# A change to a kernel

A Trainium2 kernel in raw Bass. Each change is traced through the code before it is run; then its result is given, and at the end why.

## The inputs

From the reference program:

~~~python
D_MODEL = 1024
BATCH = 1
SEQ = 256
DEPTH = 1
MIX_WIDTH = D_MODEL
CONV_CH = MIX_WIDTH // 2
RWKV_CH = MIX_WIDTH - CONV_CH
RWKV_HEAD = 64
RWKV_HEADS = RWKV_CH // RWKV_HEAD
CONV_WIDTH = 31
LORA_W = 64
LORA_A = 64
LORA_G = 128
RWKV_PROJ = 3 * RWKV_CH + LORA_W + LORA_A + LORA_G
IN_PROJ = 2 * CONV_CH + RWKV_PROJ
RWKV_SPLITS = [RWKV_CH, 2 * RWKV_CH, 3 * RWKV_CH, 3 * RWKV_CH + LORA_W, 3 * RWKV_CH + LORA_W + LORA_A]
PEER_HEADS = 8
PEER_NKEYS = 128
PEER_EXPERTS = PEER_NKEYS * PEER_NKEYS
PEER_DQ = 256
PEER_TOPK = 16
PEER_CHUNK = 128
RMS_EPS = 1e-6
LN_EPS = 1e-5
GN_EPS = 64e-5
F32 = jnp.float32
HEAD_DIM = 128
DSA_HEADS = 4
MOBA_HEADS = 4
IDX_HEADS = 8
IDX_DIM = 64
DSA_TOPK_MAX = 256
MOBA_BLOCK = 256
MOBA_TOPK = 3
D_FF = -(-8 * D_MODEL // 768) * 256
ROPE_THETA = 10000.0
EPS = 1e-6
NEG = -1e30
DSA_Q_BLOCK = 128
MOBA_Q_BLOCK = 32
DSA_W = DSA_HEADS * HEAD_DIM
MOBA_W = MOBA_HEADS * HEAD_DIM
IN_W = sum(IN_SIZES)
N_MOD = 6
def setup_inputs(seed=0):
    out = dict(first_inputs(seed))
    for name, value in second_inputs(seed + 1).items():
        if name != "x":
            out[name + "_2"] = value
    return out
def setup_inputs(seed=0):
    import zlib
    import numpy as np
    out = dict(_drawn_inputs(seed))
    spreads = {}
    factors = {'norm_mix_g': 4.509,
     'conv_dw_b': 5.268,
     'conv_ln_w': 6.759,
     'conv_ln_b': 6.914,
     'rwkv_w2': 2.905,
     'rwkv_a0': 4.147,
     'rwkv_k_k': 3.416,
     'rwkv_k_a': 3.591,
     'rwkv_gn_w': 7.424,
     'rwkv_gn_b': 7.369,
     'norm_ffn_g': 8.0,
     'g_mix_norm_2': 5.077,
     'g_ffn_norm_2': 4.07,
     'g_q_dsa_2': 8.0,
     'g_k_dsa_2': 8.0,
     'g_q_moba_2': 8.0,
     'g_k_moba_2': 8.0}
    for name, (base, spread) in spreads.items():
        noise = np.random.default_rng([zlib.crc32(name.encode()), seed]).standard_normal(out[name].shape)
        drawn = base * np.exp(spread * noise) if base else spread * noise
        out[name] = __import__('jax').numpy.asarray(drawn.astype(out[name].dtype))
    for name, factor in factors.items():
        out[name] = (out[name] * factor).astype(out[name].dtype)
    return out
~~~

## The kernel

This version passes the check below. Parts that the changes do not touch are left out, as marked.

~~~python
from contextlib import ExitStack
import numpy as np
import concourse.bass as bass
from concourse import mybir
ALU = mybir.AluOpType
ACT = mybir.ActivationFunctionType
F32 = mybir.dt.float32
U32 = mybir.dt.uint32
F32R = mybir.dt.float32r
AX_X = mybir.AxisListType.X
P = 128
D = 1024
KT = D // P
T = 256
# ... lines 15 to 19 left out
C = 64
NC = T // C
# ... lines 22 to 50 left out
SLOTS = {}
# ... lines 52 to 95 left out
def build(nc, xT_in, vecs_in, consts_in, slots_in, experts_in, out):
    with ExitStack() as ctx:
        def sb(name, shape, dt=F32):
            return ctx.enter_context(nc.sbuf_tensor(name, shape, dt))
        def sem(name):
            return ctx.enter_context(nc.semaphore(name))
        psum = [ctx.enter_context(nc.psum_tensor(f"bank{i}", [P, 512], F32)) for i in range(8)]
        ring_at = -(-nc.sbuf_base // 32) * 32
        ring = sb("ring", [P, RING, SLOT])
        xT = sb("xT", [P, KT, T])
        uT = sb("uT", [P, KT, T])
# ... lines 107 to 109 left out
        mod1 = sb("mod1", [P, 48])
        mod2 = sb("mod2", [P, 48])
        gain = sb("gain", [P, 4, KT])
        csil = sb("csil", [P, 2, KT])
        rstd = sb("rstd", [P, T])
        epsc = sb("epsc", [P, 4])
# ... lines 116 to 133 left out
        def vcol(name, j=0, n=1):
            return vec[:, VCOL[name] + j:VCOL[name] + j + n]
        ident, ones, bones = cst("ident"), cst("ones"), cst("bones")
        slot_loaded = [sem(f"slot_loaded{i}") for i in range(RING)]
        slot_used = [sem(f"slot_used{i}") for i in range(RING)]
# ... lines 139 to 149 left out
        def after(name, part=None):
# ... lines 151 to 155 left out
        class Chain:
            def __init__(self, eng, s):
                self.eng, self.s, self.n = eng, s, 0
# ... lines 159 to 161 left out
        seq_v, seq_a, seq_g = sem("seq_v"), sem("seq_a"), sem("seq_g")
# ... lines 163 to 169 left out
        GV += [(1, SLOTS["mod2"][0] + i) for i in range(12)]
        gv_row, gv_out, gv_col = sem("gv_row"), sem("gv_out"), sem("gv_col")
        mrow = area(ARENA - 512, 512)
        def pe_mod_row(pe, q):
# ... lines 174 to 177 left out
            for k in range(KT):
                ins = pe.matmul(psum[5 + q % 2][0:1, :], csil[:, which, k:k + 1], slot(n)[:, k, :],
                                start=(k == 0), stop=(k == KT - 1))
# ... lines 181 to 188 left out
        def act_mod_row(act, q):
            act.wait_ge(gv_row, q + 1)
            act.sem_inc(slot_used[GV[q][1] % RING], 1)
            if q:
                act.wait_ge(gv_col, q)
            act.copy(mrow[0:1, :], psum[5 + q % 2][0:1, :]).then_inc(gv_out, 1)
        def pe_mod(pe, first, last):
            for q in range(first, last):
                pe_mod_row(pe, q)
                if q > first:
                    pe_mod_cols(pe, q - 1)
            pe_mod_cols(pe, last - 1)
        c_ready, in_ready = sem("c_ready"), sem("in_ready")
        with nc.Block() as block:
            @block.sync
            def _(sp):
                sp.dma_start(vec[:], vecs_in).then_inc(in_ready, 16)
                load_slots(sp, 0, 2)
                sp.dma_start(con[:], consts_in).then_inc(in_ready, 16)
                sp.dma_start(xT[:], xT_in).then_inc(in_ready, 16)
                load_slots(sp, 2, after("ada"))
            @block.scalar
            def _(act):
                act.wait_ge(in_ready, 48)
                act.activation(csil[:, 0, :], vcol("c", 0, 8), ACT.Silu).then_inc(c_ready, 1)
                act.activation(csil[:, 1, :], vcol("c_2", 0, 8), ACT.Silu).then_inc(c_ready, 1)
                for q in range(4):
                    act_mod_row(act, q)
            @block.tensor
            def _(pe):
                pe.wait_ge(c_ready, 2)
                pe_mod(pe, 0, 4)
            @block.vector
            def _(dve):
                v = chain("v", dve, seq_v)
                for j, e in enumerate((RMS_EPS, LN_EPS, GN_EPS, 1.0)):
                    v(dve.memset(epsc[:, j:j + 1], e))
                dve.wait_ge(in_ready, 48)
                dve.wait_ge(gv_col, 4)
                v(dve.tensor_tensor(mod1[:, 0:16], psum[7][:, 0:16], vcol("ada_b", 0, 16), ALU.add))
# ... lines 229 to 235 stand in the diff
            act.wait_ge(s, value)
            return act.activation(dst, dst, ACT.Exp, scale=-0.5)
        def act_squares(act, ready):
            for k in range(KT):
                ready(k)
                act.activation(uT[:, k, :], xT[:, k, :], ACT.Square).then_inc(nm_sq, 1)
        def pe_sum_squares(pe):
            for k in range(KT):
# ... lines 244 to 280 stand in the diff
        xs = area(3598, NPROJ, T)
        ypad = area(7182, CT, TAPS - 1 + T)
        split_hi, split_lo, split_xhi, split_xlo = (sem("split_" + x) for x in ("hi", "lo", "xhi", "xlo"))
        class Split:
            count = xcount = 0
            def __init__(self, pieces, kts, x, at, mm, buffers=6, x_split=None):
# ... lines 287 to 292 left out
                if x_split:
                    self.xh, self.xl = x_split
                else:
                    n = x.shape[1]
                    self.xh = area(at, n, T, rounded=True)
                    self.xl = area(at + n * T, n, T, rounded=True)
# ... lines 299 to 307 stand in the diff
                    dve.tensor_tensor(self.xl[:, k:k + 2], self.x[:, k:k + 2], self.xh[:, k:k + 2],
                                      ALU.subtract).then_inc(split_xlo, 1)
            def act_hi(self, act, i):
                if i < len(self.pieces):
                    wait_slot(act, self.pieces[i][0])
                    if i >= self.buffers:
                        act.wait_ge(self.mm, self.pieces[i - self.buffers][3] + 1)
                    act.copy(self.hi[:, i % self.buffers], self.weights(i)).then_inc(split_hi, 1)
            def dve_lo(self, dve, i):
                if i < len(self.pieces):
                    dve.wait_ge(split_hi, self.base + i + 1)
                    dve.tensor_tensor(self.weights(i, True), self.weights(i), self.hi[:, i % self.buffers],
                                      ALU.subtract).then_inc(split_lo, 1)
            def act_start(self, act):
                self.act_hi(act, 0)
                self.act_x(act)
                for i in range(1, LEAD):
                    self.act_hi(act, i)
            def dve_start(self, dve):
                self.dve_lo(dve, 0)
                self.dve_x(dve)
                for i in range(1, LEAD):
                    self.dve_lo(dve, i)
            def pe_products(self, pe, i, dst, first_x=0, wait_x=True):
                pe.wait_ge(split_lo, self.base + i + 1)
                hi, lo = self.hi[:, i % self.buffers], self.weights(i, True)
                for k in range(self.kts):
                    if wait_x and k % 2 == 0:
                        pe.wait_ge(split_xlo, self.xbase + (first_x + k) // 2 + 1)
                    xh, xl = self.xh[:, first_x + k, :], self.xl[:, first_x + k, :]
                    pe.matmul(dst, hi[:, k, :], xh, start=(k == 0), stop=False)
                    pe.matmul(dst, hi[:, k, :], xl, start=False, stop=False)
                    ins = pe.matmul(dst, lo[:, k, :], xh, start=False, stop=(k == self.kts - 1))
                return ins
        LEAD = 3
        in_mm, in_ev, in_zero, in_glu = sem("in_mm"), sem("in_ev"), sem("in_zero"), sem("in_glu")
# ... lines 344 to 346 left out
        cv_acc, cv_sq, cv_mm, cv_sd, cv_out = (sem(f"cv_{x}") for x in ("acc", "sq", "mm", "sd", "out"))
        SPLIT = 8
        win = Split([(SLOTS["w_in"][0] + s, 512, col, i) for i, (s, col) in enumerate(w_in_tiles[:SPLIT])],
                    KT, uT, 10496, in_mm)
        with nc.Block() as block:
            @block.sync
            def _(sp):
                load_slots(sp, after("ada"), after("ada2"))
            @block.gpsimd
            def _(pool):
                pool.memset(pB[:, :, 0:1], 0.0).then_inc(in_zero, 1)
                pool.memset(ypad[:, :, 0:TAPS - 1], 0.0).then_inc(in_zero, 1)
            @block.tensor
            def _(pe):
                for i, (s, col) in enumerate(w_in_tiles):
                    if i >= 5:
                        pe.wait_ge(in_ev, i - 4)
                    dst = psum[i % 5][:, 0:T]
                    if i < SPLIT:
                        ins = win.pe_products(pe, i, dst)
                    else:
                        n = SLOTS["w_in"][0] + s
                        if col == 0:
                            wait_slot(pe, n)
# ... lines 371 to 377 stand in the diff
                ins.then_inc(cv_mm, 1)
                pe.wait_ge(cv_sq, 1)
# ... lines 380 to 389 stand in the diff
                    src = psum[i % 5][:, 0:T]
                    if i % 4 == 3 or i == 21:
                        act.sem_inc(slot_used[(s0 + i // 4) % RING], 1)
                    if i < 4:
                        ins = act.copy(ypad[:, i, TAPS - 1:], src)
                    elif i < 8:
                        ins = act.activation(mixT[:, i - 4, :], src, ACT.Sigmoid)
# ... lines 397 to 414 stand in the diff
                for i in range(CT):
                    dve.wait_ge(in_ev, 5 + i)
                    dve.tensor_tensor(ypad[:, i, TAPS - 1:], ypad[:, i, TAPS - 1:], mixT[:, i, :], ALU.mult).then_inc(in_glu, 1)
                for j in range(TAPS):
                    for ct in range(CT):
                        n = j * CT + ct
                        src, wc = ypad[:, ct, j:j + T], vcol("conv_dw_w", n)
                        if j == 0:
                            dve.wait_ge(in_glu, ct + 1)
                            ins = dve.tensor_scalar(mixT[:, ct, :], src, wc, vcol("conv_dw_b", ct), ALU.mult, ALU.add)
# ... lines 425 to 428 left out
                dve.wait_ge(in_ev, 22)
# ... lines 430 to 435 left out
                for ct in range(CT):
                    dve.wait_ge(cv_acc, TAPS * CT + ct + 1)
                    v(dve.scalar_tensor_tensor(mixT[:, ct, :], mixT[:, ct, :], vcol("conv_ln_w", ct), var,
                                               ALU.mult, ALU.mult))
                    dve.tensor_scalar(mixT[:, ct, :], mixT[:, ct, :], vcol("conv_ln_b", ct), None,
# ... lines 441 to 452 left out
        T2, T3, T4 = uT[:, 0:4, :], uT[:, 4:8, :], mixT[:, 4:8, :]
# ... lines 454 to 458 left out
        rw = {x: sem("rw_" + x) for x in ("zero", "xs", "th", "sg", "lora", "sigw", "a", "g", "ld", "L", "D", "sq",
                                          "ss", "nrm", "kap", "bs", "ks", "rs", "rk", "bonus", "gout", "ssmax")}
        with nc.Block() as block:
            @block.sync
            def _(sp):
                load_slots(sp, after("ada2"), after("ada3"))
            @block.gpsimd
            def _(pool):
                g = chain("g", pool, seq_g)
                for b in (BDk, BDb, BDc, BDr, BDv):
                    g(pool.memset(b[0:64, :, :, 1, :], 0.0))
                    g(pool.memset(b[64:128, :, :, 0, :], 0.0))
                pool.memset(dec[:, :, :, 0:1], 1.0).then_inc(rw["zero"], 1)
                pool.wait_ge(rw["xs"], NPROJ)
                for hh in range(2):
                    s = slice(64 * hh, 64 * hh + 64)
                    g(pool.tensor_copy(BDv[s, :, :, hh, :], by_chunk(xs[s, 8:12, :])))
            @block.vector
            def _(dve):
                v = chain("v", dve, seq_v)
                for i in (12, 13, *range(12)):
                    dve.scalar_tensor_tensor(xs[:, i, :], xs[:, i, :], vcol("rwkv_mu", i), pB[:, i, 1:T + 1],
# ... lines 481 to 483 left out
                for ct in range(CT):
                    ins = dve.tensor_scalar(T4[:, ct, :], k[:, ct, :], vcol("rwkv_k_k", ct), None, ALU.mult)
                    v(ins)
                dve.tensor_tensor(bv, T4, T4, ALU.mult).then_inc(rw["sq"], 1)
# ... lines 488 to 508 left out
                dve.wait_ge(rw["D"], 2 * CT)
# ... lines 510 to 523 left out
            def _(act):
# ... lines 525 to 527 left out
                for ct in range(CT):
                    act.wait_ge(rw["lora"], ct // 2 + 1)
                    col = slice((ct % 2) * T, (ct % 2 + 1) * T)
                    act.activation(T0[:, ct, :], psum[ct // 2][:, col], ACT.Sigmoid,
                                   bias=vcol("rwkv_w0", ct)).then_inc(rw["sigw"], 1)
                    act.activation(T1[:, ct, :], psum[2 + ct // 2][:, col], ACT.Sigmoid,
                                   bias=vcol("rwkv_a0", ct)).then_inc(rw["a"], 1)
# ... lines 535 to 544 left out
                for sign in (1, -1):
                    for ct in range(CT):
                        act.wait_ge(rw["L"], ct + 1)
                        if sign < 0:
                            act.wait_ge(rw["D"], ct + 1)
                        act.activation(dec[:, ct, :, 1:] if sign > 0 else by_chunk(T3)[:, ct], by_chunk(T3)[:, ct],
                                       ACT.Exp, scale=float(sign)).then_inc(rw["D"], 1)
# ... lines 552 to 564 left out
            def _(pe):
# ... lines 566 to 588 left out
                pe.wait_ge(rw["sq"], 1)
# ... lines 590 to 621 left out
        sq = area(512, NC, CT, C)
        rc_mm, rc_ev, rc_zero, rc_half, rc_sum, rc_var, rc_sd = (sem(f"rc_{x}") for x in ("mm", "ev", "zero", "half", "sum", "var", "sd"))
        def two(bank, n=P):
# ... lines 625 to 629 left out
        S = Steps
# ... lines 631 to 634 left out
        with nc.Block() as block:
            @block.gpsimd
            def _(pool):
                g = chain("g", pool, seq_g)
                for n in names:
                    if n not in ("tb", "tk"):
                        g(pool.memset(mat[n][0:64, :, C:P], 0.0))
                        g(pool.memset(mat[n][64:128, :, 0:C], 0.0))
                for a in (RP[0][:, :, 0, :], WM[0][:, :, 0, :], RP[1][:, :, 1, :], WM[1][:, :, 1, :]):
                    g(pool.memset(a[0:64, :, C:P], 0.0))
                    g(pool.memset(a[64:128, :, 0:C], 0.0))
                g(pool.memset(Ybd, 0.0))
                pool.memset(Ss, 0.0).then_inc(rc_zero, 1)
# ... lines 648 to 711 left out
            def _(dve):
# ... lines 713 to 716 left out
                for c in range(NC):
# ... lines 718 to 729 left out
                    def copy(k, dst):
                        for h in HALVES:
                            last(dve.tensor_copy(dst[:, tiles(h)], two(begin(k, h))))
# ... lines 733 to 803 left out
                v(dve.tensor_tensor(flat(sq), flat(yn), flat(yn), ALU.mult))
                v(dve.tensor_reduce(vr, flat(sq), AX_X, ALU.add))
# ... lines 806 to 820 left out
                for ct in range(CT):
                    v(dve.tensor_scalar(yT[:, ct, :], yT[:, ct, :], vcol("rwkv_gn_w", ct), vcol("rwkv_gn_b", ct),
# ... lines 823 to 825 left out
                v(dve.tensor_tensor(mod1[:, 16:48], psum[7][:, 16:48], vcol("ada_b", 16, 32), ALU.add))
                v(dve.scalar_tensor_tensor(gain[:, 1, :], mod1[:, 32:40], 1.0, vcol("norm_ffn_g", 0, 8), ALU.add, ALU.mult))
            @block.scalar
            def _(act):
                act.wait_ge(rc_var, 1)
                act.activation(st[:, 2], st[:, 1], ACT.Sqrt).then_inc(rc_sd, 1)
        if STOP == "rwkv":
            return
        def residual_block(tag, name, tiles, rhs, gates, load, at, width=512, kts=KT, buffers=6, x_split=None,
                           squares=True):
            mm, ev = sem(tag + "_mm"), sem(tag + "_ev")
# ... lines 837 to 839 left out
            with nc.Block() as block:
                @block.sync
                def _(sp):
                    load_slots(sp, *load)
                @block.tensor
                def _(pe):
                    for i in range(len(tiles)):
                        sp3.pe_products(pe, i, psum[i][:, 0:T], wait_x=not x_split).then_inc(mm, 1)
                    if squares:
                        pe_sum_squares(pe)
                @block.scalar
                def _(act):
                    sp3.act_hi(act, 0)
                    if not x_split:
                        sp3.act_x(act)
                    for i in range(1, LEAD):
                        sp3.act_hi(act, i)
                    for i in range(len(tiles)):
                        sp3.act_hi(act, i + LEAD)
                        if squares:
                            act.wait_ge(ev, i + 1)
                            act.activation(uT[:, i, :], xT[:, i, :], ACT.Square).then_inc(nm_sq, 1)
                @block.vector
                def _(dve):
                    sp3.dve_lo(dve, 0)
                    if not x_split:
                        sp3.dve_x(dve)
                    for i in range(1, LEAD):
                        sp3.dve_lo(dve, i)
                    for i, (s, _) in enumerate(tiles):
                        sp3.dve_lo(dve, i + LEAD)
                        dve.wait_ge(mm, i + 1)
                        dve.scalar_tensor_tensor(xT[:, i, :], psum[i][:, 0:T], gates[:, i:i + 1], xT[:, i, :],
                                                 ALU.mult, ALU.add).then_inc(ev, 1)
                        if i == len(tiles) - 1 or tiles[i + 1][0] != s:
                            dve.sem_inc(slot_used[(s0 + s) % RING], 1)
        eight = [(i // 4, (i % 4) * P) for i in range(8)]
# ... lines 877 to 883 stand in the diff
        wq_mm, wq_ev, ut_mm = sem("wq_mm"), sem("wq_ev"), sem("ut_mm")
        wq = Split([(SLOTS["w_q"][0] + i // 4, 512, (i % 4) * P, i) for i in range(NHP)], KT, uT, 6144, wq_mm)
        with nc.Block() as block:
            @block.sync
            def _(sp):
# ... lines 889 to 912 stand in the diff
                        act.copy(utok[:, tt, 512 * h:512 * h + 512], psum[4 + 2 * tt + h][:, :])
                s0 = SLOTS["w_q"][0]
                for i in range(NHP):
                    wq.act_hi(act, i + LEAD)
                    act.wait_ge(wq_mm, i + 1)
                    if i % 4 == 3:
                        act.sem_inc(slot_used[(s0 + i // 4) % RING], 1)
                    act.copy(qT[:, i, :], psum[i % 4][:, 0:T]).then_inc(wq_ev, 1)
        top = area(6144, TT, NHP, TOPK)
        topi = area(6656, TT, NHP, TOPK)
        topu = area(7168, TT, NHP, TOPK).bitcast(U32)
        work = area(7680, 8, P)
        keys = area(17000, NHP, NKEYS)
# ... lines 926 to 937 left out
        keys_out, sc_mm, sc_used, tk_ready, tk_best, tk_exp = (sem(x) for x in ("keys_out", "sc_mm", "sc_used", "tk_ready", "tk_best", "tk_exp"))
        with nc.Block() as block:
            @block.sync
            def _(sp):
                load_slots(sp, after("w_q"), after("mod2"))
            @block.tensor
            def _(pe):
                pe.wait_ge(keys_out, 1)
                for g in range(2 * CT):
# ... lines 947 to 954 left out
                    if g in (4, 7):
                        pe_mod(pe, *((12, 14) if g == 4 else (14, 24)))
            @block.vector
            def _(dve):
                v = chain("v", dve, seq_v)
                count = [0]
                def lanes(ops, n):
                    for op in ops:
                        for j in range(n):
                            if op is not ops[0]:
# ... lines 965 to 1008 left out
            def _(act):
                n = SLOTS["keys"][0]
                wait_slot(act, n)
                act.copy(keys, slot(n, NKEYS, NHP)).then_inc(keys_out, 1)
# ... lines 1013 to 1039 left out
        pe_copied = sem("pe_copied")
        row_loaded = [sem(f"row_loaded{j}") for j in range(GRING)]
        staged, pstaged, rows_used, dotted, gelued, diag_ready, z_ready, turn = (
            sem(x) for x in ("staged", "pstaged", "rows_used", "dotted", "gelued", "diag_ready", "z_ready", "turn"))
        px_ev, px_mm, px_out = sem("px_ev"), sem("px_mm"), sem("px_out")
        with nc.Block() as block:
            @block.vector
            def _(dve):
                dve.tensor_copy(prob2, prob.rearrange("p t h k -> p t (h k)"))
                dve.tensor_copy(expert2, expert)
        LOOPS = NSEL // BODY
        with nc.Block() as block:
# ... lines 1052 to 1069 left out
            def _(dve):
# ... lines 1071 to 1078 left out
                for tt in range(TT):
                    with dve.Fori(0, LOOPS) as i:
# ... lines 1081 to 1083 left out
                        for q in range(BODY):
                            dve.wait_ge(row_loaded[q % GRING], i * 32 + (tt * LOOPS * 32 + 16 * (q // GRING + 1)))
                            dve.tensor_tensor_reduce(dump, rows[:, q % GRING, 0:D], utok[:, tt, :], 1.0, 0.0,
# ... lines 1087 to 1092 left out
            def _(act):
                for tt in range(TT):
                    with act.Fori(0, LOOPS) as i:
                        for q in range(BODY):
                            act.wait_ge(dotted, i * BODY + (tt * NSEL + q + 1))
                            act.activation(hgel[:, q:q + 1], hdot[:, q:q + 1], ACT.Gelu).then_inc(gelued, 1)
            @block.tensor
            def _(pe):
# ... lines 1101 to 1104 left out
                for tt in range(TT):
                    with pe.Fori(0, LOOPS) as i:
                        for q in range(BODY):
                            pe.wait_ge(diag_ready, i * BODY + (tt * NSEL + q + 2))
                            for h in range(2):
                                ins = pe.matmul(psum[2 * tt + h][:, :], diag[:, q % DIAGS, :],
                                                rows[:, q % GRING, D + 512 * h:D + 512 * h + 512],
                                                start=False, stop=False, skip_group_check=True)
                            ins.then_inc(rows_used, 1)
        with nc.Block() as block:
            @block.scalar
            def _(act):
                for tt in range(TT):
                    for h in range(2):
                        act.copy(ptok[:, tt, 512 * h:512 * h + 512], psum[2 * tt + h][:, :]).then_inc(px_ev, 1)
                act_squares(act, lambda k: act.wait_ge(px_out, k + 1))
            @block.tensor
            def _(pe):
                pe.wait_ge(px_ev, 2 * TT)
                for b in range(4):
                    for kk in range(2):
                        for tt in range(TT):
                            k = 2 * b + kk
                            ins = pe.transpose(psum[4 + b][:, kk * T + tt * P:kk * T + (tt + 1) * P],
                                               ptok[:, tt, k * P:(k + 1) * P], ident)
                    ins.then_inc(px_mm, 1)
                pe_sum_squares(pe)
            @block.vector
            def _(dve):
                for k in range(KT):
                    dve.wait_ge(px_mm, k // 2 + 1)
                    dve.scalar_tensor_tensor(xT[:, k, :], psum[4 + k // 2][:, (k % 2) * T:(k % 2 + 1) * T],
# ... lines 1137 to 1144 stand in the diff
        sgate = area(7424, 2 * KT, T)
        wi = area(11520, TT, HEADS)
        IDX_SCALE = (8 ** -0.5) * (64 ** -0.5)
        full = slice(0, P)
        def item(kind, s, col, dst, func=ACT.Copy, scale=1.0):
            return kind, s, col, dst, func, scale
# ... lines 1151 to 1160 left out
        i2_mm, i2_ev = sem("i2_mm"), sem("i2_ev")
        i2_feat = [n for n, it in enumerate(items) if it[0] == "feat"]
        wi2 = Split([(SLOTS["w_in2"][0] + items[n][1], 512, items[n][2], n) for n in i2_feat], KT, uT, 11552, i2_mm)
        with nc.Block() as block:
            @block.sync
            def _(sp):
                load_slots(sp, after("mod2"), after("w_in2"))
            @block.tensor
            def _(pe):
                s0 = SLOTS["w_in2"][0]
                for n, (kind, s, col, *_) in enumerate(items):
# ... lines 1172 to 1176 left out
                    if kind == "feat":
                        wi2.pe_products(pe, i2_feat.index(n), bank[:, 0:T]).then_inc(i2_mm, 1)
                        continue
                    for half in range(2 if kind == "key" else 1):
                        for k in range(KT):
                            if kind == "key":
                                o, l, r = bank[64 * half:64 * half + 64, 0:T], w[:, k, 0:64], uT[:, k, :]
                            elif kind == "token":
                                o, l, r = bank[:, :], uT[:, k, col * P:(col + 1) * P], w[:, k, :]
                            else:
                                o, l, r = bank[:, 0:HEADS], uT[:, k, col * P:(col + 1) * P], w[:, k, 64:64 + HEADS]
                            ins = pe.matmul(o, l, r, start=(k == 0), stop=(k == KT - 1))
                    ins.then_inc(i2_mm, 1)
# ... lines 1190 to 1196 stand in the diff
                    act.wait_ge(i2_mm, n + 1)
                    if n == len(items) - 1 or items[n + 1][1] != s:
                        act.sem_inc(slot_used[(s0 + s) % RING], 1)
                    width = {"feat": T, "key": T, "token": CH, "weight": HEADS}[kind]
# ... lines 1201 to 1207 stand in the diff
            return
        rope = slot(SLOTS["rope"][0], P, 32).rearrange("p k n -> p (k n)")
        cos, sin = (rope[:, 0:T], rope[:, 512:512 + T]), (rope[:, T:512], rope[:, 512 + T:1024])
# ... lines 1211 to 1215 left out
        hr = {x: sem("hr_" + x) for x in ("sq", "mm", "iev", "sev", "rec", "nrm", "cs", "rev", "fin")}
        gains2 = ("g_q_dsa_2", "g_k_dsa_2", "g_q_moba_2", "g_k_moba_2")
        gt_mm, gt_ev = sem("gt_mm"), sem("gt_ev")
        def pe_gate(pe, n):
# ... lines 1220 to 1222 left out
            for k in range(KT):
                ins = pe.matmul(psum[4 + n % 4][:, 0:T], slot(SLOTS["gates"][0] + n // 4)[:, k, (n % 4) * P:(n % 4 + 1) * P],
                                uT[:, k, :], start=(k == 0), stop=(k == KT - 1))
# ... lines 1226 to 1232 left out
        with nc.Block() as block:
            @block.tensor
            def _(pe):
                wait_slot(pe, SLOTS["rope"][0])
                for g in range(GROUPS):
# ... lines 1238 to 1246 left out
                    if 3 <= g < 11:
                        pe.wait_ge(hr["sq"], (g - 3) // 2 + 1)
# ... lines 1249 to 1262 left out
            def _(act):
                for i in range(4):
                    act.activation(rs[:, 4 * i:4 * i + 4, :], qk[:, 4 * i:4 * i + 4, :], ACT.Square).then_inc(hr["sq"], 1)
                for g in range(3, 11):
                    act.wait_ge(hr["mm"], g + 1)
                    act.activation(rs[:, 2 * g - 6:2 * g - 4, :], psum[g % 4][:, :].rearrange("p (j t) -> p j t", j=2),
                                   ACT.Ln, bias=epsc[:, 0:1], scale=1.0 / HD).then_inc(hr["sev"], 1)
# ... lines 1270 to 1304 left out
        ix_mm, ix_relu, ix_acc, ix_top = sem("ix_mm"), sem("ix_relu"), sem("ix_acc"), sem("ix_top")
        width = [P * (tt + 1) for tt in range(TT)]
        with nc.Block() as block:
            @block.tensor
            def _(pe):
                for n in range(TT * HEADS):
                    tt, h = n // HEADS, n % HEADS
                    s = slice(64 * (h % 2), 64 * (h % 2) + 64)
                    if n >= 4:
                        pe.wait_ge(ix_relu, n - 3)
                    pe.matmul(psum[n % 4][:, 0:width[tt]], qki[s, h // 2, tt * P:(tt + 1) * P],
                              qki[s, 4, 0:width[tt]], start=True, stop=True).then_inc(ix_mm, 1)
                for n in range(4, 8):
                    pe_gate(pe, n)
            @block.scalar
            def _(act):
                for n in range(TT * HEADS):
                    tt = n // HEADS
                    act.wait_ge(ix_mm, n + 1)
                    if n >= 4:
                        act.wait_ge(ix_acc, n - 3)
                    act.activation(relu[:, n % 4, 0:width[tt]], psum[n % 4][:, 0:width[tt]],
                                   ACT.Relu).then_inc(ix_relu, 1)
                act_gates(act, 4, 8)
            @block.vector
            def _(dve):
                for n in range(TT * HEADS):
# ... lines 1332 to 1335 left out
                    dst = score[:, tt, 0:width[tt]]
# ... lines 1337 to 1366 left out
        at = {x: sem("at_" + x) for x in ("s", "sm", "max", "exp", "rec", "p", "t", "pT", "o", "oT")}
# ... lines 1368 to 1370 left out
        with nc.Block() as block:
            @block.sync
            def _(sp):
                load_slots(sp, after("w_in2"), after("gates"))
# ... lines 1375 to 1430 left out
            def _(act):
                for n in range(NI + 3):
                    if n < NI:
                        b, h, tt, w = what(n)
                        act.wait_ge(at["max"], n + 1)
                        act.activation(sm[:, n % 4, 0:w], sm[:, n % 4, 0:w], ACT.Exp, bias=nmax[:, n:n + 1],
                                       accum_out=psm[:, n:n + 1]).then_inc(at["exp"], 1)
                    if 2 <= n < NI + 2:
# ... lines 1439 to 1442 left out
                        act.copy(pT[:, m % 2, 0:w], psum[4 + m % 2][:, 0:w]).then_inc(at["pT"], 1)
                    if n >= 3:
                        b, h, tt, w = what(n - 3)
                        act.wait_ge(at["o"], n - 2)
                        act.copy(mixT[:, 4 * b + h, tt * P:(tt + 1) * P], psum[6 + (n - 3) % 2][:, 0:P]).then_inc(at["oT"], 1)
        if STOP == "attn":
            return
        merged = area(15648, KT, T)
        gated = area(17696, 4, T)
        br_mm, br_ev, br_t = sem("br_mm"), sem("br_ev"), sem("br_t")
        wbr = Split([(SLOTS["w_br"][0] + n // 8, D, (n % 8) * P, n) for n in range(16)], 4, mixT, 19840, br_mm)
        with nc.Block() as block:
            @block.sync
            def _(sp):
                load_slots(sp, after("gates"), after("w_br"))
            @block.tensor
            def _(pe):
                for n in range(16):
                    if n >= 8:
                        pe.wait_ge(br_ev, n - 7)
                    wbr.pe_products(pe, n, psum[n % 8][:, 0:T], 4 * (n // 8)).then_inc(br_mm, 1)
            @block.scalar
            def _(act):
                wbr.act_start(act)
                for n in range(LEAD, 16):
                    wbr.act_hi(act, n)
            @block.vector
            def _(dve):
                s0 = SLOTS["w_br"][0]
                wbr.dve_start(dve)
                for n in range(16):
                    b, m = n // 8, n % 8
                    wbr.dve_lo(dve, n + LEAD)
# ... lines 1476 to 1478 left out
                    dst = gated[:, m % 4, :] if b else merged[:, m, :]
                    if b and m >= 4:
                        dve.wait_ge(br_t, m - 3)
                    dve.tensor_tensor(dst, psum[n % 8][:, 0:T], sgate[:, n, :], ALU.mult).then_inc(br_ev, 1)
                    if b:
                        dve.wait_ge(br_ev, n + 1)
                        dve.tensor_tensor(merged[:, m, :], merged[:, m, :], dst, ALU.add).then_inc(br_t, 1)
# ... lines 1486 to 1492 stand in the diff
        wgu = Split([(SLOTS["w_gu"][0] + n // 4, 512, (n % 4) * P, n) for n in range(4 * NGU)], KT, uT, 5632, gu_mm)
        ffh, ffl = area(15872, FT, T, rounded=True), area(21504, FT, T, rounded=True)
        ff_hi = sem("ff_hi")
        with nc.Block() as block:
            @block.sync
            def _(sp):
                load_slots(sp, after("w_out2"), after("w_gu"))
            @block.tensor
            def _(pe):
                for n in range(4 * NGU):
                    s, j = n // 4, n % 4
                    if s >= 2:
                        if j < 2:
                            pe.wait_ge(gu_act, 2 * (s - 2) + j + 1)
                        else:
                            pe.wait_ge(gu_ev, 2 * (s - 2) + j - 1)
# ... lines 1509 to 1515 stand in the diff
                    if j < 2:
                        act.wait_ge(gu_mm, m + 1)
                        act.activation(ff[:, 2 * s + j, :], psum[m % 8][:, 0:T], ACT.Silu).then_inc(gu_act, 1)
                    elif s:
                        n = 2 * (s - 1) + j - 2
                        act.wait_ge(gu_ev, n + 1)
                        act.copy(ffh[:, n, :], ff[:, n, :]).then_inc(ff_hi, 1)
                for n in (FT - 2, FT - 1):
                    act.wait_ge(gu_ev, n + 1)
# ... lines 1525 to 1531 stand in the diff
                    if j >= 2:
                        n = 2 * s + j - 2
# ... lines 1534 to 1545 left out
        residual_block("dn", "w_down", [(i, 0) for i in range(8)], ff, mod2[:, 40:48],
                       (after("w_gu"), NSLOTS), 0, width=P, kts=FT, buffers=4, x_split=(ffh, ffl), squares=False)
        out_done = sem("out_done")
        with nc.Block() as block:
            @block.sync
            def _(sp):
                sp.dma_start(out, xT[:]).then_inc(out_done, 16)
                sp.wait_ge(out_done, 16)
STOP = None
def kernel(**inputs):
# ... lines 1556 to 1574 left out
    tiles(SLOTS["w_in"][0] + 5, np.concatenate([wi, np.zeros((D, 256), np.float32)], axis=1))
# ... lines 1576 to 1579 left out
    fill("mod2", w["w_mod_2"][0])
# ... lines 1581 to 1587 left out
    tiles(s + 4, np.concatenate([wi[:, 2048:2120], np.zeros((D, 440), np.float32)], axis=1))
# ... lines 1589 to 1602 left out
    xT = np.ascontiguousarray(w["x"][0].T.reshape(KT, P, T).transpose(1, 0, 2))
    nc = bacc.Bacc("TRN2", target_bir_lowering=False, num_devices=1)
    arrays = {"xT_in": xT, "vecs_in": vecs, "consts_in": consts, "slots_in": slots, "experts_in": experts}
# ... lines 1606 to 1612 left out
~~~

## The check

Each version is built for the chip and then run in the instruction-level simulator with its race detector on. The run must end, and the outputs must be finite and agree with the reference within bounds. A version can fail by a data race, a semaphore race, a deadlock, NaN or inf, wrong values, a read of memory that it has not written, or a refusal by the build. The simulator fills memory that was never written with NaN and refuses most reads of bytes that still belong to an earlier tile. The race detector takes semaphore waits and drains, with what follows from them, as order. Queue order serves between TensorE's matmuls and transposes, except in the row-tile case below; on another engine it does not order a compute instruction's write after an earlier compute instruction's read, whatever the distance. It also counts as data races, when nothing orders them, two engines on one PSUM bank and 32-partition quadrant, reads included; two matmuls from different row tiles of one tiling mode into one bank and quadrant; and two Pool instructions in which different Q7 cores both read or both write the same 16 partitions, the cores being counted from each operand's start partition. A wait on an engine's compute instruction covers its earlier compute instructions. Most reads of SBUF or PSUM bytes last written under another tensor's name are refused, padding included.

## Change 1, to the kernel above

~~~diff
--- before.py
+++ after.py
@@ -229,7 +229,8 @@
                 v(dve.scalar_tensor_tensor(gain[:, 0, :], mod1[:, 8:16], 1.0, vcol("norm_mix_g", 0, 8), ALU.add, ALU.mult))
         if STOP == "mod":
             return
-        nm_sq, nm_ms, nm_rstd, nm_n = (sem("nm_" + x) for x in ("sq", "ms", "rstd", "n"))
+        nm_sq, nm_ms, nm_rstd, nm_n, nm_shift = (sem("nm_" + x) for x in ("sq", "ms", "rstd", "n", "shift"))
+        shifted = [0]
         norms = [0]
         def inverse_root(act, dst, src, scale, eps, s, value):
             act.activation(dst, src, ACT.Ln, bias=eps, scale=scale).then_inc(s, 1)
@@ -244,37 +245,44 @@
                 pe.wait_ge(nm_sq, KT * norms[0] + k + 1)
                 ins = pe.matmul(psum[0][:, 0:T], ones, uT[:, k, :], start=(k == 0), stop=(k == KT - 1))
             ins.then_inc(nm_ms, 1)
-        def norm_block(gains, shifts, dst, fresh=False, then=False):
-            with nc.Block() as block:
-                @block.scalar
-                def _(act):
-                    if fresh:
-                        act_squares(act, lambda k: None)
-                    act.wait_ge(nm_ms, norms[0] + 1)
-                    inverse_root(act, rstd[:], psum[0][:, 0:T], 1.0 / D, epsc[:, 0:1], nm_rstd,
-                                 2 * norms[0] + 1).then_inc(nm_rstd, 1)
-                    if shifts is not None:
-                        for k in range(KT):
-                            act.wait_ge(nm_n, KT * norms[0] + k + 1)
-                            act.activation(dst[:, k, :], dst[:, k, :], ACT.Identity, bias=shifts[:, k:k + 1])
-                    if then:
-                        act_squares(act, lambda k: act.wait_ge(nm_n, KT * norms[0] + k + 1))
-                @block.tensor
-                def _(pe):
-                    if fresh:
-                        pe_sum_squares(pe)
-                    if then:
-                        norms[0] += 1
-                        pe_sum_squares(pe)
-                        norms[0] -= 1
-                @block.vector
-                def _(dve):
-                    dve.wait_ge(nm_rstd, 2 * norms[0] + 2)
-                    for k in range(KT):
-                        dve.scalar_tensor_tensor(dst[:, k, :], xT[:, k, :], gains[:, k:k + 1], rstd[:],
-                                                 ALU.mult, ALU.mult).then_inc(nm_n, 1)
-            norms[0] += 1
-        norm_block(gain[:, 0, :], mod1[:, 0:8], uT, fresh=True)
+        class Norm:
+            def __init__(self, gains, shifts):
+                self.n, self.gains, self.shifts = norms[0], gains, shifts
+                norms[0] += 1
+            def act(self, act, split):
+                act.wait_ge(nm_ms, self.n + 1)
+                inverse_root(act, rstd[:], psum[0][:, 0:T], 1.0 / D, epsc[:, 0:1], nm_rstd,
+                             2 * self.n + 1).then_inc(nm_rstd, 1)
+                split.act_hi(act, 0)
+                for k in range(KT + 2):
+                    if k < KT:
+                        act.wait_ge(nm_n, KT * self.n + k + 1)
+                        act.activation(uT[:, k, :], uT[:, k, :], ACT.Identity,
+                                       bias=self.shifts[:, k:k + 1]).then_inc(nm_shift, 1)
+                        shifted[0] += 1
+                    if k >= 2 and k % 2:
+                        act.wait_ge(nm_shift, shifted[0] - min(k, KT - 1) + k - 2)
+                        split.act_x_pair(act, k - 3)
+                for i in range(1, LEAD):
+                    split.act_hi(act, i)
+            def dve(self, dve, split):
+                dve.wait_ge(nm_rstd, 2 * self.n + 2)
+                for k in range(KT):
+                    dve.scalar_tensor_tensor(uT[:, k, :], xT[:, k, :], self.gains[:, k:k + 1], rstd[:],
+                                             ALU.mult, ALU.mult).then_inc(nm_n, 1)
+                    if k == 2:
+                        split.dve_lo(dve, 0)
+                split.dve_x(dve)
+                for i in range(1, LEAD):
+                    split.dve_lo(dve, i)
+        with nc.Block() as block:
+            @block.scalar
+            def _(act):
+                act_squares(act, lambda k: None)
+            @block.tensor
+            def _(pe):
+                pe_sum_squares(pe)
+        mix_norm = Norm(gain[:, 0, :], mod1[:, 0:8])
         if STOP == "norm1":
             return
         pB = area(0, NPROJ, T + 1)
@@ -299,9 +307,11 @@
             def weights(self, i, rounded=False):
                 n, width, col, _ = self.pieces[i]
                 return slot(n, width, self.kts, rounded)[:, :, col:col + P]
+            def act_x_pair(self, act, k):
+                act.copy(self.xh[:, k:k + 2], self.x[:, k:k + 2]).then_inc(split_xhi, 1)
             def act_x(self, act):
                 for k in range(0, self.x.shape[1], 2):
-                    act.copy(self.xh[:, k:k + 2], self.x[:, k:k + 2]).then_inc(split_xhi, 1)
+                    self.act_x_pair(act, k)
             def dve_x(self, dve):
                 for k in range(0, self.x.shape[1], 2):
                     dve.wait_ge(split_xhi, self.xbase + k // 2 + 1)
@@ -371,7 +381,7 @@
                         for k in range(KT):
                             ins = pe.matmul(dst, slot(n)[:, k, col:col + P], uT[:, k, :], start=(k == 0), stop=(k == KT - 1))
                     ins.then_inc(in_mm, 1)
-                pe_mod(pe, 4, 6)
+                pe.wait_ge(in_ev, 22)
                 pe.wait_ge(cv_acc, TAPS * CT)
                 for ct in range(CT):
                     ins = pe.matmul(psum[0][:, 0:T], ones, mixT[:, ct, :], start=(ct == 0), stop=(ct == CT - 1))
@@ -380,10 +390,11 @@
                 for ct in range(CT):
                     ins = pe.matmul(psum[1][:, 0:T], ones, sqc[:, ct, :], start=(ct == 0), stop=(ct == CT - 1))
                 ins.then_inc(cv_mm, 1)
+                pe_mod(pe, 4, 6)
             @block.scalar
             def _(act):
                 s0 = SLOTS["w_in"][0]
-                win.act_start(act)
+                mix_norm.act(act, win)
                 for i in range(22):
                     win.act_hi(act, i + LEAD)
                     act.wait_ge(in_mm, i + 1)
@@ -397,18 +408,18 @@
                     else:
                         ins = act.copy(pB[:, i - 8, 1:], src)
                     ins.then_inc(in_ev, 1)
-                for q in (4, 5):
-                    act_mod_row(act, q)
                 act.wait_ge(cv_acc, TAPS * CT + CT)
                 act.activation(sqc, mixT[:, 0:CT, :], ACT.Square).then_inc(cv_sq, 1)
                 act.wait_ge(cv_mm, 2)
                 inverse_root(act, var, psum[1][:, 0:T], 1.0 / CH, epsc[:, 1:2], cv_sd, 1).then_inc(cv_sd, 1)
                 act.wait_ge(cv_out, CT)
                 act.activation(mixT[:, 0:CT, :], mixT[:, 0:CT, :], ACT.Silu).then_inc(seq_a, 1)
+                for q in (4, 5):
+                    act_mod_row(act, q)
             @block.vector
             def _(dve):
                 v = chain("v", dve, seq_v)
-                win.dve_start(dve)
+                mix_norm.dve(dve, win)
                 for i in range(LEAD, SPLIT):
                     win.dve_lo(dve, i)
                 dve.wait_ge(in_zero, 2)
@@ -877,7 +888,7 @@
         residual_block("o1", "w_out", eight, mixT, mod1[:, 16:24], (after("ada3"), after("w_out")), 0)
         if STOP == "w_out":
             return
-        norm_block(gain[:, 1, :], mod1[:, 24:32], uT)
+        ffn_norm = Norm(gain[:, 1, :], mod1[:, 24:32])
         NHP = 2 * HEADS
         qT = area(0, NHP, T)
         utok = area(4096, TT, D)
@@ -889,24 +900,25 @@
                 load_slots(sp, after("w_out"), after("w_q"))
             @block.tensor
             def _(pe):
+                wq.pe_products(pe, 0, psum[0][:, 0:T]).then_inc(wq_mm, 1)
                 for tt in range(TT):
                     for h in range(2):
                         for j in range(4):
                             ins = pe.transpose(psum[4 + 2 * tt + h][:, j * P:(j + 1) * P],
                                                uT[:, 4 * h + j, tt * P:(tt + 1) * P], ident)
                         ins.then_inc(ut_mm, 1)
-                for i in range(NHP):
+                for i in range(1, NHP):
                     if i >= 4:
                         pe.wait_ge(wq_ev, i - 3)
                     wq.pe_products(pe, i, psum[i % 4][:, 0:T]).then_inc(wq_mm, 1)
             @block.vector
             def _(dve):
-                wq.dve_start(dve)
+                ffn_norm.dve(dve, wq)
                 for i in range(LEAD, NHP):
                     wq.dve_lo(dve, i)
             @block.scalar
             def _(act):
-                wq.act_start(act)
+                ffn_norm.act(act, wq)
                 for tt in range(TT):
                     for h in range(2):
                         act.wait_ge(ut_mm, 2 * tt + h + 1)
@@ -1137,8 +1149,24 @@
                                              mod1[:, 40 + k:41 + k], xT[:, k, :], ALU.mult, ALU.add).then_inc(px_out, 1)
         if STOP == "peer":
             return
-        norm_block(vcol("final_g", 0, 8), None, xT, then=True)
-        norm_block(gain[:, 2, :], mod2[:, 0:8], uT)
+        with nc.Block() as block:
+            @block.scalar
+            def _(act):
+                act.wait_ge(nm_ms, norms[0] + 1)
+                inverse_root(act, rstd[:], psum[0][:, 0:T], 1.0 / D, epsc[:, 0:1], nm_rstd,
+                             2 * norms[0] + 1).then_inc(nm_rstd, 1)
+                act_squares(act, lambda k: act.wait_ge(nm_n, KT * norms[0] + k + 1))
+            @block.vector
+            def _(dve):
+                dve.wait_ge(nm_rstd, 2 * norms[0] + 2)
+                for k in range(KT):
+                    dve.scalar_tensor_tensor(xT[:, k, :], xT[:, k, :], vcol("final_g", k), rstd[:],
+                                             ALU.mult, ALU.mult).then_inc(nm_n, 1)
+            @block.tensor
+            def _(pe):
+                norms[0] += 1
+                pe_sum_squares(pe)
+        mix2_norm = Norm(gain[:, 2, :], mod2[:, 0:8])
         qk = area(0, 16, T)
         qki = area(4096, 5, T)
         vtok = area(5376, 2, TT, CH)
@@ -1190,7 +1218,7 @@
             @block.scalar
             def _(act):
                 s0 = SLOTS["w_in2"][0]
-                wi2.act_start(act)
+                mix2_norm.act(act, wi2)
                 for n, (kind, s, col, dst, func, scale) in enumerate(items):
                     if kind == "feat":
                         wi2.act_hi(act, i2_feat.index(n) + LEAD)
@@ -1201,7 +1229,7 @@
                     act.activation(dst, psum[n % 8][:, 0:width], func, scale=scale).then_inc(i2_ev, 1)
             @block.vector
             def _(dve):
-                wi2.dve_start(dve)
+                mix2_norm.dve(dve, wi2)
                 for i in range(LEAD, len(i2_feat)):
                     wi2.dve_lo(dve, i)
         if STOP == "w_in2":
@@ -1486,7 +1514,7 @@
         if STOP == "merged":
             return
         residual_block("o2", "w_out2", eight, merged, mod2[:, 16:24], (after("w_br"), after("w_out2")), 0)
-        norm_block(gain[:, 3, :], mod2[:, 24:32], uT)
+        ffn2_norm = Norm(gain[:, 3, :], mod2[:, 24:32])
         ff = area(0, FT, T)
         gu_mm, gu_act, gu_ev = sem("gu_mm"), sem("gu_act"), sem("gu_ev")
         NGU = SLOTS["w_gu"][1]
@@ -1509,7 +1537,7 @@
                     wgu.pe_products(pe, n, psum[n % 8][:, 0:T]).then_inc(gu_mm, 1)
             @block.scalar
             def _(act):
-                wgu.act_start(act)
+                ffn2_norm.act(act, wgu)
                 for m in range(4 * NGU):
                     s, j = m // 4, m % 4
                     wgu.act_hi(act, m + LEAD)
@@ -1525,7 +1553,7 @@
                     act.copy(ffh[:, n, :], ff[:, n, :]).then_inc(ff_hi, 1)
             @block.vector
             def _(dve):
-                wgu.dve_start(dve)
+                ffn2_norm.dve(dve, wgu)
                 for m in range(4 * NGU):
                     s, j = m // 4, m % 4
                     wgu.dve_lo(dve, m + LEAD)
~~~

### Trace

1. The diff, hunk by hunk.
 - Norm hunk: adds semaphore `nm_shift` and list `shifted`. `norm_block` becomes class `Norm` (Act and DVE parts on `uT`, `rstd`, `psum[0]`, `nm_ms`, `nm_rstd`, `nm_n`, `split_*`), plus one block of squares and sums.
 - Split: `act_x_pair` is factored out.
 - w_in block: `pe_mod(pe, 4, 6)` and both `act_mod_row` calls move to the end, and `pe.wait_ge(in_ev, 22)` is added. `mix_norm` replaces the starts.
 - w_q block: `ffn_norm` is fused, and product 0 (bank 0) goes ahead of the transposes (banks 4 to 7).
 - After peer: an inline final-gain block, then `mix2_norm`, fused in w_in2.
 - w_gu block: `ffn2_norm` is fused.

2. Norm indices. The first block runs with `norms[0]` = 0: `nm_sq` waits 1 to 8, then `nm_ms` = 1. `mix_norm` takes n=0 and leaves 1. Block o1 waits `nm_sq` 9 to 16. `ffn_norm` takes n=1 and leaves 2. The px block waits 17 to 24, giving `nm_ms` = 3.
 The inline block uses 2: `nm_ms` 3, `nm_rstd` 5 and 6, `nm_n` 17 to 24. Its tensor body raises the index to 3 and waits `nm_sq` 25 to 32. `mix2_norm` takes n=3: `nm_ms` 4, `nm_rstd` 7 and 8, `nm_n` 25 to 32. Block o2 runs with 4 and `ffn2_norm` takes n=4. Totals produced agree: two `nm_rstd` and eight `nm_n` per norm.

3. Does the lasting `norms[0] += 1` in the tensor body disturb the other bodies? The old code restored it. Scalar and vector bodies are written before the tensor body, so with bodies traced in written order they see 2. `Norm(...)` comes after the block and sees 3. Only a builder that traced the tensor body ahead of the others would break this; the Block code is not printed. The passing code also advances Python counters inside bodies, such as `count` and `shifted`-like chains, which does not decide the order. A small doubt stays here.

4. `nm_shift` arithmetic, with S the value of `shifted[0]` on entry. At k=3 four shifts have been issued: the wait is S+4-3+1 = S+2, then pair 0, which needs shifts 0 and 1. At k=5: S+6-5+3 = S+4, pair 2. At k=7: S+8-7+5 = S+6, pair 4. At k=9 no new shift is issued: S+8-7+7 = S+8, pair 6. k=8 does nothing. S is 0, 8, 16, 24 over the four fused norms, and only Act increments this semaphore, so no alternative set of increments can meet a wait. Four pairs give four `split_xhi`, as `act_x` did.

5. The in-place chain on `uT`. DVE writes `uT[:, k]` after `dve.wait_ge(nm_rstd, 2 * self.n + 2)`. That follows Exp, which follows Ln, which follows `nm_ms`, after every sum matmul had read the squares in `uT`. Act waits `nm_n` 8n+k+1 before the Identity. The pair copy waits for the completed shifts. DVE's `xl` subtraction reads `uT` after `dve.wait_ge(split_xhi, ...)`, whose copy waited on the shift. Every read here has a semaphore edge.

6. Can Norm deadlock? DVE issues products k=0,1,2, then `dve_lo(0)` waits for `split_hi` base+1. Act issued `split.act_hi(act, 0)` before its first `nm_n` wait, so the copy needs only its slot. SP loads that slot in an earlier block and earlier users have ended. DVE then goes on with k=3 to 7, and Act serves them. In `dve_x`, pair 0 needs xhi 1, which Act issues after `nm_n` for k=3; DVE has issued all eight by then. `act_hi` for 1 and 2 come after the pairs, and DVE asks for them after `dve_x`. The order matches, with no cycle.

7. Bank 0: Ln reads `psum[0]` in the same block where PE now writes it. PE's first product does `pe.wait_ge(split_lo, self.base + i + 1)`. That `dve_lo(0)` sits on DVE after `nm_rstd` 2n+2 was met, so Ln has completed. The PSUM page counts any two engines on a bank and quadrant, and this edge separates them. In w_in `i=0` is bank 0, in w_q product 0, in w_gu `n=0`: all guarded.

8. w_q transposes read raw `uT`. Product 0 loops k to 7 and waits `split_xlo` xbase+4, which follows the last xhi and so shift 8. PE runs its queue in order, so the transposes are issued after that wait. Their outputs are banks 4 to 7, not touched by the norm. This explains moving product 0 forward. Act afterwards waits `ut_mm` 1 to 4, then `wq_mm` 1 upward; PE's product 1 needs `split_lo` 2, already fed by LEAD copies. Product 4 waits `wq_ev` 1, which Act gives after product 0. `act_hi(6)` waits for piece 0's product, done. `range(1, NHP)` keeps the total at NHP.

9. w_in2: raw readers of `uT` are the key, token and weight items. If item 0 were one of them, PE would read `uT` and write bank 0 unguarded. The list is left out. The visible layout packs `wi[:, 2048:2120]` (64 key columns and 8 weight columns) in the fifth slot, and `qk` has 16 feature tiles, which points to features first; the item order itself is not printed. With a feat first, xlo base+4 covers the rest. In w_gu every product goes through Split. In w_in pieces 8 to 21 read `uT` raw after piece 0's waits.

10. The moved mod rows. Formerly PE's conv sums into banks 0 and 1 followed rows whose `gv_out` came after all evictions. Tiles 20 and 21 lie in banks 0 and 1 (i % 5), evicted by Act with `in_ev` 21 and 22. The new `pe.wait_ge(in_ev, 22)` closes that. Banks 5 and 6 are the row banks, 7 the columns; the block's other work stays in 0 to 4.
 Act order: squares, `cv_mm` 2, inverse root, `cv_out`, Silu, then rows 4 and 5. PE order: both sums, row 4, row 5, cols 4, cols 5. Row copy 4 waits `gv_row` 5 and `gv_col` 4, already reached; copy 5 waits `gv_col` 5, from cols 4, which needs copy 4 only. No cycle. DVE reads columns 16 on first in the recurrence block. SP's ring waits for the row slots fall in a later block or behind w_in slots released without the rows; the slot table is left out, but the rows were already last on PE.
 `mrow` lies in the last 512 of the arena. `ffl` reaches 21504+5632 = 27136, so `mrow` starts at 26624 or above, over w_in's 10496+4096+6144 = 20736. Lines of the conv tail on DVE are partly left out.

11. Early split buffers: `hi` for w_q is at 6144 to 12288, `xh`/`xl` at 12288 to 16384; their former users are in earlier blocks. `utok` 4096 to 6144 and `qT` 0 to 4096 are clear. `pool.memset` on `pB` and `ypad` ends at or below 10496 and touches neither `uT` nor the split area.

12. The inline block: Act squares `xT` into `uT` after `nm_n` 17+k; PE's first write to bank 0 waits `nm_sq` 25, issued after Ln completed (through `nm_rstd` 6 and `nm_n`). DVE's in-place `xT` write is read after its own increment. `vcol("final_g", k)` gives the same column as before. Operands keep legal types: Act writes the rounded `xh`, and DVE the rounded `xl`.

13. Weighing. No fault was found in the printed lines. What stays open is the tracing order of step 3 and the item order of step 9. The riskiest new access is PE's write of `psum[0]` next to Act's Ln read, closed by `pe.wait_ge(split_lo, self.base + i + 1)` behind DVE's `nm_rstd` wait. A pass is expected.

Verdict before the run: it passes the check (chance of passing: 91 in 100).

### Result

The version passed the check.

## Why change 1 passed

A near version failed with a data race:

~~~text
PsumBankConflict: PSUM bank conflict (core 0): PE WRITE(bank0) and the earlier Activation READ(bank0) both use PSUM bank 0, partitions 0-31, and nothing orders them: the earlier instruction is Activation instruction #57 and engine PE is only synchronized with Activation instructions through #53.
Prior Instruction I-749 : ACT TensorCopy wait:S[in_mm]>=21 out=[dt.float32@arena_set+3085:[[28500, 128], [1, 256]]] in=[dt.float32@bank0_set:[[512, 128], [1, 256]]]  update:S[in_ev]++1
[cut]
~~~

From that version to this one:

~~~diff
--- before.py
+++ after.py
@@ -382,4 +382,5 @@
                             ins = pe.matmul(dst, slot(n)[:, k, col:col + P], uT[:, k, :], start=(k == 0), stop=(k == KT - 1))
                     ins.then_inc(in_mm, 1)
+                pe.wait_ge(in_ev, 22)
                 pe.wait_ge(cv_acc, TAPS * CT)
                 for ct in range(CT):
~~~

The easiest place to break was PSUM bank 0 at the end of the w_in block. Tiles use `psum[i % 5]`, so tile 20 lies in bank 0, and PE then starts the conv sum into `psum[0][:, 0:T]`. The added `pe.wait_ge(in_ev, 22)` makes every Act eviction complete first.

The near version differs only by that line. Its message names the Act copy waiting `S[in_mm]>=21`, which is tile 20, as instruction #57, with PE synchronized through #53. That fits PE's last tile wait: `i - 4` with i=21 gives `in_ev` 17, the eviction of tile 16, four Act instructions earlier. `cv_acc` at `TAPS * CT` = 124 adds nothing, because DVE has waited only for `in_ev` 8 by then; its `in_ev` 22 wait stands after the taps.

Before the change, `pe_mod(pe, 4, 6)` stood ahead of the sums, and Act's row copies followed all evictions. PE's wait on `gv_out`, likely in the unprinted `pe_mod_cols`, protected the bank. Bank 1, with tile 21, is also covered by `pe.wait_ge(cv_sq, 1)`, since that square follows the evictions on Act. The rule is in the message, and the PSUM page has it too: two engines on one bank and quadrant need an order, reads included.

On a chip. No chip run of this version is shown, and a pass in the simulator leaves that open.

The trace in hindsight. The forecast was right. Step 10 decided it: tiles 20 and 21 fall in banks 0 and 1, and the new wait closes both; the near run confirms bank 0.

Step 10 is false in "the rows were already last on PE": formerly `pe_mod(pe, 4, 6)` stood before both conv sums, as the same step says at its start. The rows became last only with this change.

Step 13 names Ln's read of bank 0 as the riskiest access, although removing the wait of step 10 is what fails.

The pass settles the tracing order of step 3, the item order of step 9 and the ring loads and conv tail of step 10. Steps 9 and 10 rested on left-out lines, and step 11 on the unprinted place of `hi`.

To carry over. When work is moved off a spot between PSUM evictions on one engine and the next TensorE write to the same bank, check which semaphore wait inside the moved work ordered the two, and whether a remaining or added wait covers the last eviction of that bank.
